# A change to a kernel

A Trainium2 kernel in raw Bass. Each change is traced through the code before it is run; then its result is given, and at the end why.

## The inputs

From the reference program:

~~~python
D_MODEL = 1024
BATCH = 1
SEQ = 256
DEPTH = 2
MIX_WIDTH = D_MODEL
HEAD_DIM = 64
ATTN_WIDTH = D_MODEL // 2
N_Q_HEADS = ATTN_WIDTH // HEAD_DIM
N_KV_HEADS = N_Q_HEADS // 4
KV_WIDTH = N_KV_HEADS * HEAD_DIM
WINDOW = 128
BLOCK = 128
ROPE_THETA = 500000.0
ROPE_DIM = HEAD_DIM // 4
CONV_WIDTH = D_MODEL // 4
CONV_K = 3
POOL_WIDTH = D_MODEL // 4
POOL_WINDOWS = (2, 4, 8, 16)
POOL_GROUP = POOL_WIDTH // len(POOL_WINDOWS)
IN_WIDTH = ATTN_WIDTH + 2 * KV_WIDTH + 3 * CONV_WIDTH + POOL_WIDTH
IN_SPLITS = (ATTN_WIDTH,
             ATTN_WIDTH + KV_WIDTH,
             ATTN_WIDTH + 2 * KV_WIDTH,
             ATTN_WIDTH + 2 * KV_WIDTH + CONV_WIDTH,
             ATTN_WIDTH + 2 * KV_WIDTH + 2 * CONV_WIDTH,
             ATTN_WIDTH + 2 * KV_WIDTH + 3 * CONV_WIDTH)
PEER_HEADS = 8
PEER_NKEYS = 128
PEER_EXPERTS = PEER_NKEYS * PEER_NKEYS
PEER_QDIM = 256
PEER_TOPK = 16
PEER_CHUNK = 128
EPS = 1e-6
MASK_VALUE = -1e30
DEPTH_2 = 1
MIX_WIDTH_2 = D_MODEL
def setup_inputs(seed=0):
    out = dict(first_inputs(seed))
    for name, value in second_inputs(seed + 1).items():
        if name != "x":
            out[name + "_2"] = value
    return out
def setup_inputs(seed=0):
    import zlib
    import numpy as np
    out = dict(_drawn_inputs(seed))
    spreads = {}
    factors = {'norm1_g': 3.465,
     'norm2_g': 3.67,
     'q_norm_g': 8.0,
     'k_norm_g': 8.0,
     'attn_sink': 8.0,
     'mix_norm_w_2': 2.824,
     's5_lambda_re_2': 64.0,
     's5_lambda_im_2': 37.752,
     's5_log_dt_2': 38.032,
     's5_b_re_2': 52.384,
     's5_b_im_2': 52.056,
     's5_c_re_2': 54.224,
     's5_c_im_2': 52.008,
     'ssd_conv_b_2': 6.32,
     'ssd_d_2': 168.807,
     'ssd_norm_w_2': 4.289,
     'xa_norm_w_2': 8.0,
     'mem_norm_w_2': 8.0,
     'ffn_norm_w_2': 4.759,
     'ffn_conv_b_2': 33.946,
     'final_norm_w_2': 21.977}
    for name, (base, spread) in spreads.items():
        noise = np.random.default_rng([zlib.crc32(name.encode()), seed]).standard_normal(out[name].shape)
        drawn = base * np.exp(spread * noise) if base else spread * noise
        out[name] = __import__('jax').numpy.asarray(drawn.astype(out[name].dtype))
    for name, factor in factors.items():
        out[name] = (out[name] * factor).astype(out[name].dtype)
    return out
~~~

## The kernel

This version passes the check below. Parts that the changes do not touch are left out, as marked.

~~~python
import math
from contextlib import ExitStack
import concourse.bass as bass
from concourse import mybir
ALU = mybir.AluOpType
ACT = mybir.ActivationFunctionType
F32 = mybir.dt.float32
F32R = mybir.dt.float32r
I32 = mybir.dt.int32
U32 = mybir.dt.uint32
AX_X = mybir.AxisListType.X
P = 128
T = 256
TT = T // P
D = 1024
KD = D // P
# ... lines 17 to 20 left out
HIGHS = 4
# ... lines 22 to 26 left out
U_WQ, N_WQ = 72, 16
# ... lines 28 to 37 left out
AHEAD = 22
AHEAD_PICK = 11
# ... lines 40 to 60 left out
PRE = 3
def expert_unit(i):
    if i < 2 * AHEAD:
        return i if i < 2 else 2 * i - 2 - i % 2
    if i < 4 * AHEAD - 2:
        return 4 * ((i - 2 * AHEAD) // 2) + 4 + i % 2
    return i
def layer_stream(layer):
    first = layer * PER_LAYER
    units, place = [], {}
    for name, u, n in (("in", U_IN, N_IN), ("out", U_OUT, N_OUT), ("wq", U_WQ, N_WQ)):
# ... lines 72 to 78 left out
    after = (layer + 1) * PER_LAYER
    rest = [(after + U_ADA + i, i) for i in range(N_ADA)] + [(after + U_ADB + i, 16 + i) for i in range(N_ADB - HOISTED)]
    return own + rest if layer + 1 < DEPTH else own
PLACES = [layer_stream(layer) for layer in range(DEPTH)]
# ... lines 83 to 85 left out
STARTS = [sum(len(units) for units, _ in PLACES[:n]) for n in range(DEPTH + 1)]
# ... lines 87 to 90 left out
    def mark(self, ins, name):
        self.n[name] = self.n.get(name, 0) + 1
        ins.then_inc(self.sems(name), 1)
# ... lines 94 to 96 left out
    def wait(self, name, value):
        self.eng.wait_ge(self.sems(name), value)
def program(nc, wstream, consts, mixconst, crow, xT, memT, pos, vec2, s5b, s5c, wglu, wdt, out):
    ctx = ExitStack()
    with ctx:
# ... lines 102 to 114 left out
        HOT = nc.alloc_sbuf_tensor_at("one_hots", [P, HIGHS, D], F32, offset=-(-nc.sbuf_base // 32) * 32)
        RING_HI = sb("ring_hi", [P, HIGHS, D], F32R)
# ... lines 117 to 119 left out
        CST = sb("consts_sb", [P, C_COLS])
# ... lines 121 to 124 left out
        RS = sb("rstd", [P, 3, T])
# ... lines 126 to 128 left out
        J = sb("routes", [P, 3, T])
        PS = ctx.enter_context(nc.psum_tensor("banks", [P, 8, 512], F32))
        SPILL = nc.dram_tensor("spill", (DEPTH, AHEAD, P, 512), F32, kind="Internal").ap()
        CROW_KEPT = nc.dram_tensor("c_row_kept", (P, D), F32, kind="Internal").ap()
        RAW = [RS[:, 0:2, :].rearrange("p a t -> p (a t)"), PK[:, 0:512], J[:, 0:2, :].rearrange("p a t -> p (a t)")]
# ... lines 134 to 138 left out
        def S(name):
            if name not in named:
                named[name] = pools[0][len(named)]
            return named[name]
# ... lines 143 to 156 left out
        iota = CST[:, C_IOTA:C_IOTA + P]
# ... lines 158 to 189 left out
        class Tiles:
            def __init__(self):
                self.n = 0
            def bank(self, pe):
                return self.bank_after(pe, "bank_emptied")
# ... lines 195 to 214 left out
        def parts_of(u):
            return RING_HI[:, u % HIGHS, :], RING_LO[:, u % SLOTS, :]
# ... lines 217 to 246 left out
        def split_high(act, u, fresh):
            arrived(act.eng, u)
            if not fresh:
                act.eng.wait_ge(units_used, u - HIGHS + 1)
            act.mark(act.eng.activation(RING_HI[:, u % HIGHS, :], RING[:, u % SLOTS, :], ACT.Copy), "high")
        def split_low(v, u, n):
            v.wait("high", n + 1)
            v.mark(v.eng.tensor_tensor(RING_LO[:, u % SLOTS, :], RING[:, u % SLOTS, :],
                                       RING_HI[:, u % HIGHS, :].bitcast(F32), ALU.subtract), "split")
        def operand_high(act, hi, full, n, ready, name):
            for k in range(n):
                act.wait(ready, k + 1)
                act.mark(act.eng.activation(hi[:, k, :], full[:, k, :], ACT.Copy), name)
        def operand_low(v, lo, full, hi, n, name, done):
            for k in range(n):
                v.wait(name, k + 1)
                v.mark(v.eng.tensor_tensor(lo[:, k, :], full[:, k, :], hi[:, k, :].bitcast(F32), ALU.subtract), done)
# ... lines 264 to 276 left out
        def norm_inverse(v, width, name, bank=1):
            v.wait(name + "_sum", 1)
            v(nc.vector.tensor_scalar(RS[:, 0, :], PS[:, bank, 0:T], 1.0 / width, EPS, ALU.mult, ALU.add),
              name + "_var")
            v(nc.vector.reciprocal(RS[:, 1, :], RS[:, 0, :]), name + "_inverse")
        def norm_root(act, name):
            act.wait(name + "_inverse", 1)
            act(nc.scalar.activation(RS[:, 2, :], RS[:, 1, :], ACT.Sqrt), name + "_rstd")
        def norm_apply(v, dst, src, gain, shift, name):
            v.wait(name + "_rstd", 1)
            v(nc.vector.tensor_tensor(dst, src, RS[:, 2:3, :].to_broadcast([P, KD, T]), ALU.mult),
# ... lines 288 to 312 left out
        def spread_rstd(pe):
            pe.wait_ge(S("x_rstd"), 1)
            for tt in range(TT):
                mm = pe.matmul(PS[:, 0, tt * P:(tt + 1) * P], RT[:, 2 + tt:3 + tt].to_broadcast([P, P]), ident,
# ... lines 317 to 321 left out
        def flow_low(v, dst, shift, k):
            v.wait("h_high", k + 1)
            if shift is None:
                i = nc.vector.tensor_tensor(H_LO[:, k, :], dst[:, k, :], H_HI[:, k, :].bitcast(F32), ALU.subtract)
            else:
                i = nc.vector.scalar_tensor_tensor(H_LO[:, k, :], dst[:, k, :], col(shift, k),
                                                   H_HI[:, k, :].bitcast(F32), ALU.add, ALU.subtract)
# ... lines 329 to 336 left out
        def high_flow(act, src, shift):
            for k in range(KD):
                act.wait("h_scaled", k + 1)
                if shift is None:
                    i = nc.scalar.activation(H_HI[:, k, :], src[:, k, :], ACT.Copy)
# ... lines 342 to 373 left out
        with nc.Block() as block:
# ... lines 375 to 406 left out
            def _(sc):
# ... lines 408 to 419 left out
                for u in range(PRE):
                    split_high(act, u, True)
# ... lines 422 to 461 left out
        for layer in range(DEPTH):
            S_IN, S_OUT, S_WQ, S_EXP = (STARTS[layer] + PLACES[layer][1][n] for n in ("in", "out", "wq", "exp"))
            S_END = S_EXP + N_EXP
# ... lines 465 to 486 left out
            with nc.Block() as block:
# ... lines 488 to 661 left out
                def _(sc):
                    act = Steps(sc, S)
                    high_flow(act, H, MOD[:, 0:8])
                    def next_high(i):
                        split_high(act, S_IN + i, False)
                    def drain(i):
                        sc.wait_ge(units_used, used(S_IN + i))
                        src = PS[:, 2 + i % 3, 0:T]
                        if i < VALUES:
                            gain = L_KG if i == 0 else L_QG
                            act.mark(sc.activation(QSQ[:, i, :], src, ACT.Square), "qk_squares")
                            act.mark(sc.activation(Z[:, i, :], src, ACT.Copy, scale=LV[:, gain:gain + 1]), "z_copied")
                        elif i in (POOLED, POOLED + 1):
                            act.mark(sc.activation(PU[:, i - POOLED, 8:8 + T], src, ACT.Copy), "z_copied")
                        else:
                            act.mark(sc.activation(Z[:, i, :], src, ACT.Copy), "z_copied")
# ... lines 678 to 687 left out
                    def probs_copy(hh):
                        act.wait("probs_turned", hh + 1)
                        act.mark(sc.activation(PT[:, hh, :, :].rearrange("p a b -> p (a b)"), PS[:, 6 + hh % 2, :],
                                               ACT.Copy), "probs_taken")
                    def attended_high(j):
                        act.wait("attended", j + 1)
                        act.mark(sc.activation(MIX_HI[:, j, :], PS[:, j % 2, 0:T], ACT.Copy), "mix_high")
                    split_high(act, S_IN + PRE, True)
# ... lines 696 to 714 left out
                    act.mark(sc.activation(VP[:, :, 0, 0:64], vt[:, :, 0, :], ACT.Copy), "v_padded")
                    act.mark(sc.activation(VP[:, :, 1, 64:128], vt[:, :, 1, :], ACT.Copy), "v_padded")
# ... lines 717 to 728 left out
                    split_high(act, S_OUT, False)
# ... lines 730 to 735 left out
                    split_high(act, S_OUT + 1, False)
# ... lines 737 to 739 left out
                    split_high(act, S_OUT + 2, False)
# ... lines 741 to 744 left out
                    for i in range(2):
                        act.mark(sc.activation(MIX_HI[:, 6 + i, :], PS[:, 5, i * T:(i + 1) * T], ACT.Copy,
                                               scale=LV[:, L_PSC + i:L_PSC + i + 1]), "pool_high")
                    for i in range(2):
                        act.wait("conv_mixed", i + 1)
                        act.mark(sc.activation(MIX_HI[:, 4 + i, :], MIX[:, 4 + i, :], ACT.Copy), "conv_high")
                    attended_high(3)
                    split_high(act, S_OUT + 3, False)
                    for i in range(N_OUT):
                        if i + HIGHS < N_OUT + PRE:
                            split_high(act, S_OUT + i + HIGHS, False)
# ... lines 756 to 759 left out
                def _(dve):
# ... lines 761 to 784 left out
                    def maxes(j):
# ... lines 786 to 790 left out
                        v.mark(dve.tensor_tensor(ESK[:, o], LV[:, s], MX[:, o], ALU.subtract), "maxes")
                    def probabilities(j):
# ... lines 793 to 797 left out
                        v.mark(dve.tensor_tensor(SC[:, o, :], SC[:, o, :], SUM[:, o].unsqueeze(2).to_broadcast([P, 4, T]),
                                                 ALU.mult), "probs")
                    def attended_low(j):
                        v.wait("mix_high", j + 1)
                        v.mark(dve.tensor_tensor(MIX_LO[:, j, :], PS[:, j % 2, 0:T], MIX_HI[:, j, :].bitcast(F32),
                                                 ALU.subtract), "mix_low")
# ... lines 804 to 811 left out
                    v.mark(dve.tensor_copy(KEY_ROWS.rearrange("p t (h d) -> p t h d", h=2),
                                           QI[:, 16:20].rearrange("p (h t) -> p t h", t=2).unsqueeze(3)
                                           .to_broadcast([P, 2, 2, 64])), "key_rstd")
# ... lines 815 to 858 left out
                    v.mark(dve.tensor_tensor(PL, PL, PU[:, :, 8:8 + T], ALU.subtract), "pooled")
# ... lines 860 to 879 left out
                    for i in range(2):
                        v.mark(dve.scalar_tensor_tensor(MIX_LO[:, 6 + i, :], PS[:, 5, i * T:(i + 1) * T],
                                                        LV[:, L_PSC + i:L_PSC + i + 1], MIX_HI[:, 6 + i, :].bitcast(F32),
                                                        ALU.mult, ALU.subtract), "pool_low")
# ... lines 884 to 886 left out
                    for i in range(2):
                        v.wait("conv_high", i + 1)
                        v.mark(dve.tensor_tensor(MIX_LO[:, 4 + i, :], MIX[:, 4 + i, :], MIX_HI[:, 4 + i, :].bitcast(F32),
                                                 ALU.subtract), "conv_low")
# ... lines 891 to 899 left out
                                                        X[:, i, :], ALU.mult, ALU.add), "x_mixed")
                        if i + HIGHS < N_OUT + PRE:
                            split_low(v, S_OUT + i + HIGHS, N_IN + i + HIGHS - PRE)
                        modulation(12 + 3 * i // 2, 12 + 3 * (i + 1) // 2)
                    if layer == 0:
                        v.wait("modulated", N_LATE)
                        v(dve.tensor_tensor(MOD[:, 24:40], MOD[:, 24:40], LV[:, L_BADA + 24:L_BADA + 40], ALU.add), "mod")
                        v(dve.tensor_scalar(S1G[:, 8:16], MOD[:, 32:40], 1.0, None, ALU.add), "mod")
                        v(dve.tensor_tensor(S1G[:, 8:16], S1G[:, 8:16], LV[:, L_N2:L_N2 + 8], ALU.mult), "mod")
                    token_inverse(v)
                    v.wait("x_mixed", N_OUT)
                    v.wait("rstd_spread", 1)
            end_of_block()
            a = Arena()
            Q = a(16, T)
            KS = a(32, P)
            V16 = a(32, 16)
            I16 = a(32, 16, dt=U32)
            I16F = a(32, 16)
            CAND = a(16, 16, 16)
            TOP = a(16, 16)
            POS, PA, PB = a(16, 16, dt=U32), a(16, 16, dt=U32), a(16, 16, dt=U32)
            AF, BF = a(T), a(T)
            OH = a(T, 16)
            SEL = a(2, T)
            GT = a(16, 16)
            GS = a(16)
# ... lines 927 to 939 stand in the diff
                    stream(sp, S_WQ + SLOTS, S_EXP)
                    def spill(p):
                        sp.wait_ge(S("ahead_gelu"), p + 1)
                        sp.dma_start(SPILL[layer, p], STAGE[:, p % 2, :]).then_inc(spilled[p % 2], 16)
                    for i in range(2 * AHEAD + SLOTS):
                        stream(sp, S_EXP + i, S_EXP + i + 1)
                        if i >= SLOTS + 3 and i % 2:
                            spill((i - SLOTS - 3) // 2)
                        if i == 2 * AHEAD:
                            for p in range(2):
                                sp.wait_ge(spilled[p], kept + 16)
                                if p == 1:
                                    sp.wait_ge(S("keys_copied"), 8)
                                sp.dma_start(RAW[p], SPILL[layer, p]).then_inc(S(f"reloaded{p}"), 16)
                    spill(AHEAD - 1)
                    for p in range(2):
                        sp.wait_ge(S(f"reloaded{p}"), 16)
                @block.tensor
                def _(pe):
                    tiles = Tiles()
                    tiles.n = PRE
                    def keys(h):
                        pe.wait_ge(S("q_copied"), 2 * h + 2)
                        if h >= 2:
                            pe.wait_ge(S("keys_copied"), h - 1)
                        for m in range(4):
                            tt, half = m // 2, m % 2
# ... lines 967 to 970 left out
                    for h in range(1, 8):
                        for i in range(PRE if h == 1 else 2 * h, 2 * h + 2):
                            b = tiles.bank_after(pe, "q_copied")
# ... lines 974 to 976 left out
                    keys(7)
                    tiles.n = 0
                    def ahead():
                        for p in range(AHEAD):
                            if p >= 2:
                                pe.wait_ge(S("ahead_gelu"), p - 1)
                            for e in range(2):
                                u = S_EXP + 2 * p + e
                                arrived(pe, u)
                                if p + e == 0:
                                    pe.wait_ge(S("h_whole"), KD)
                                for k in range(KD):
                                    mm = pe.matmul(PS[:, 6 + p % 2, e * T:(e + 1) * T],
                                                   RING[:, u % SLOTS, k * P:(k + 1) * P], H32[:, k, :],
                                                   start=(k == 0), stop=(k == KD - 1))
                                    if k == KD - 1:
                                        mm.then_inc(units_used, 1)
                                    yield
                    first = ahead()
                    for _ in range(2 * KD * AHEAD_PICK):
                        next(first)
                    for i in range(3):
                        pe.wait_ge(S("by_tile"), i + 1)
                        b = tiles.bank(pe)
                        for tt in range(TT):
                            mm = pe.transpose(PS[:, b, tt * P:(tt + 1) * P], PICK[:, i, tt * P:(tt + 1) * P], ident)
# ... lines 1003 to 1016 stand in the diff
                        pass
                @block.scalar
                def _(sc):
                    act = Steps(sc, S)
                    high_flow(act, H32, MOD[:, 24:32])
                    split_high(act, S_WQ + PRE, True)
                    for k in range(KD):
                        act.wait("h_low", k + 1)
                        act.mark(sc.activation(H32[:, k, :], H32[:, k, :], ACT.Identity, bias=col(MOD[:, 24:32], k)),
                                 "h_whole")
                    nxt = Drain(sc)
                    def keys(h):
                        act.wait("key_scored", h + 1)
                        act.mark(sc.activation(KS[:, 4 * h:4 * h + 4, :].rearrange("p a b -> p (a b)"),
                                               PS[:, h % 2, :], ACT.Copy), "keys_copied")
                    for i in range(N_WQ):
                        sc.wait_ge(units_used, used(S_WQ + i))
                        act.mark(sc.activation(Q[:, i, :], PS[:, nxt(), 0:T], ACT.Copy), "q_copied")
                        if i + HIGHS < N_WQ:
                            split_high(act, S_WQ + i + HIGHS, False)
                        if i % 2 and i >= 3:
                            keys(i // 2 - 1)
                    keys(7)
                    nxt.n = 0
                    def ahead_gelu(p):
                        sc.wait_ge(units_used, used(S_EXP + 2 * p + 1))
                        if p >= 2:
                            sc.wait_ge(spilled[p % 2], kept + 16 * (p // 2))
                        act.mark(sc.activation(STAGE[:, p % 2, :], PS[:, 6 + p % 2, :], ACT.Gelu), "ahead_gelu")
                    def by_tile(i, src):
                        act.wait("routed", i + 1)
                        act.mark(sc.activation(PICK[:, i, :].rearrange("p (t h k) -> p h t k", h=8, t=TT),
                                               src.rearrange("p (h t k) -> p h t k", h=8, t=TT), ACT.Copy),
                                 "by_tile")
                    for p in range(6):
                        ahead_gelu(p)
                    act.wait("centred", 1)
                    act(sc.activation(GT, GT, ACT.Exp), "gate_exp")
                    for p in range(6, 9):
                        ahead_gelu(p)
                    by_tile(0, SEL[:, 0, :])
                    for p in range(9, AHEAD_PICK):
                        ahead_gelu(p)
                    by_tile(1, SEL[:, 1, :])
# ... lines 1061 to 1077 stand in the diff
                    act.wait("g_copied", GROUPS)
# ... lines 1079 to 1089 stand in the diff
                    norm_flow(v, H32, S1G[:, 8:16], MOD[:, 24:32])
                    split_low(v, S_WQ + PRE, 0)
                    def top16(rows, src, val, idx):
                        for half in range(2):
                            o = slice(8 * half, 8 * half + 8)
                            for r in rows:
                                v.mark(dve.max(val[:, r, o], src(r)), "top")
                            v.wait("top", v.n["top"])
                            for r in rows:
                                v.mark(dve.max_index(idx[:, r, o], val[:, r, o], src(r)), "top")
                            if half == 0:
                                for r in rows:
                                    v.mark(dve.match_replace(src(r), val[:, r, o], src(r), -3e38), "top")
                            v.wait("top", v.n["top"])
                    for h in range(8):
                        for i in (2 * h, 2 * h + 1):
                            if i + HIGHS < N_WQ:
                                split_low(v, S_WQ + i + HIGHS, i + HIGHS - PRE)
                        if h >= 1:
                            v.wait("keys_copied", h)
                            top16(range(4 * h - 4, 4 * h), lambda r: KS[:, r, :], V16, I16)
                    v.wait("keys_copied", 8)
                    top16(range(28, 32), lambda r: KS[:, r, :], V16, I16)
                    v(dve.tensor_copy(I16F, I16), "pick")
                    pair = V16.rearrange("p (g h) k -> p g h k", h=2)
                    v(dve.tensor_tensor(CAND, pair[:, :, 0, :].unsqueeze(3).to_broadcast([P, 16, 16, 16]),
                                        pair[:, :, 1, :].unsqueeze(2).to_broadcast([P, 16, 16, 16]), ALU.add), "pick")
                    flat = CAND.rearrange("p g i j -> p g (i j)")
                    top16(range(16), lambda r: flat[:, r, :], TOP, POS)
                    v(dve.tensor_tensor(GT, TOP, TOP[:, :, 0:1].to_broadcast([P, 16, 16]), ALU.subtract), "centred")
                    v(dve.tensor_scalar(PA, POS, 4, None, ALU.logical_shift_right), "pick")
                    v(dve.tensor_scalar(PB, POS, 15, None, ALU.bitwise_and), "pick")
                    ipair = I16F.rearrange("p (g h) k -> p g h k", h=2)
                    for n, (pi, pf) in enumerate(((PA, AF), (PB, BF))):
                        v(dve.tensor_copy(pf, pi.rearrange("p a b -> p (a b)")), "pick")
                        v(dve.tensor_tensor(OH, pf.unsqueeze(2).to_broadcast([P, T, 16]),
                                            iota16.unsqueeze(1).to_broadcast([P, T, 16]), ALU.is_equal), "pick")
                        oh4 = OH.rearrange("p (g k) j -> p g k j", g=16)
                        v(dve.tensor_tensor(oh4, oh4, ipair[:, :, n, :].unsqueeze(2).to_broadcast([P, 16, 16, 16]),
                                            ALU.mult), "pick")
                        v(dve.tensor_reduce(SEL[:, n, :], OH, AX_X, ALU.add), "routed")
                    v.wait("gate_exp", 1)
# ... lines 1132 to 1145 stand in the diff
                    v.wait("split", highs + PRE)
            end_of_block()
            with nc.Block() as block:
                E, E_LO, E_HI = WK[:, :, 0:512], WK_LO[:, :, 0:512], WK_LO[:, :, 512:1024]
                CROWX = AR[:, 0:D]
                ADAX = [AR[:, D * (b + 1):D * (b + 2)] for b in range(4)]
                Y = AR[:, P * T - 2 * D:P * T].rearrange("p (a d) -> p a d", a=TT)
                hoisted = hoisted_units(layer)
                @block.sync
                def _(sp):
                    def reload(p):
                        if p >= 3:
                            sp.wait_ge(S("weighted"), p - 2)
                        sp.wait_ge(spilled[p % 2], kept + 16 * (p // 2 + 1))
                        sp.dma_start(RAW[p % 3], SPILL[layer, p]).then_inc(S(f"reloaded{p % 3}"), 16)
                    reload(2)
                    def hoist(k):
                        if k == 0:
                            sp.wait_ge(S("weighted"), 10)
                            sp.dma_start(CROWX, CROW_KEPT).then_inc(S("c_row"), 16)
                        if 0 <= k < len(hoisted):
                            if k >= 4:
                                sp.wait_ge(S("hoisted"), k - 3)
                            sp.dma_start(ADAX[k % 4], wstream[hoisted[k][0]]).then_inc(S(f"ada{k % 4}"), 16)
                    k = 0
                    for i in range(V0 + SLOTS, N_EXP + SLOTS):
                        stream(sp, S_EXP + i, S_EXP + i + 1)
                        if i < 4 * AHEAD + 2:
                            if i > V0 + SLOTS and i % 2:
                                reload((i - V0 - SLOTS - 1) // 2 + 3)
                                if i > V0 + SLOTS + 20:
# ... lines 1177 to 1186 left out
                def _(pe):
                    def made_before(pe, i, r):
                        if i >= V0 + PRE or i < V0:
                            pe.wait_ge(S("split"), r * SLOTS + (i + 1 - V0 - PRE))
                    def first_product(i, r, bank):
                        for e in range(2):
                            made_before(pe, i + e, r)
                            unit_product(pe, PS[:, bank, e * T:(e + 1) * T], S_EXP + i + e, H_HI, H_LO)\
                                .then_inc(units_used, 1)
                    def second_product(i, r, s, j, first=False, last=False):
                        pe.wait_ge(S("gated"), j + 1)
                        for e in range(2):
                            made_before(pe, i + e, r)
                            o = slice(e * T, (e + 1) * T)
                            unit_wide(pe, S_EXP + i + e, E_HI[:, s, o], E_LO[:, s, o], first and e == 0,
                                      last and e == 1, "y_bank" if last and e == 1 else None)\
                                .then_inc(units_used, 1)
                    def step(r, q, gelu=True):
                        j = r * 2 + q
                        if gelu:
                            pe.wait_ge(S("gelu_done"), j - AHEAD)
                        first_product(2 + 4 * q, r, 1 - q)
                        second_product(4 + 4 * q, r, q, j)
                    for p in range(AHEAD - 1):
                        second_product(V0 + 2 * p, 0, p % 2, p, first=(p == 0))
                    step(AHEAD // 2 - 1, 1, False)
                    step(AHEAD // 2, 0, False)
                    step(AHEAD // 2, 1)
                    with pe.Fori(AHEAD // 2 + 1, 31) as r:
# ... lines 1216 to 1232 left out
                def _(sc):
                    def high(i, r):
                        u = S_EXP + i
                        sc.wait_ge(loaded[u % SLOTS], 16 * (u // SLOTS + 1) + 16 * r)
                        sc.wait_ge(units_used, r * SLOTS + (u - HIGHS + 1))
                        sc.activation(RING_HI[:, u % HIGHS, :], RING[:, u % SLOTS, :], ACT.Copy)\
                            .then_inc(S("high"), 1)
                    def e_high(j, s):
                        sc.wait_ge(S("weighted"), j + 1)
                        sc.activation(E_HI[:, s, :], E[:, s, :], ACT.Copy).then_inc(S("e_high"), 1)
                    def step(r, q):
                        j, i = r * 2 + q, 4 * q
                        high(2 + i, r)
                        sc.wait_ge(units_used, r * SLOTS + (S_EXP + i))
# ... lines 1247 to 1251 left out
                    for p in range(AHEAD - 1):
                        if p == PRE // 2:
                            for q in range(2):
                                sc.wait_ge(spilled[q], kept + 16 * (AHEAD // 2))
                        if 2 * p >= PRE:
                            high(V0 + 2 * p, 0)
                        if 2 * p + 1 >= PRE:
                            high(V0 + 2 * p + 1, 0)
                        e_high(p, p % 2)
                    high(4 * AHEAD - 2, 0)
                    high(4 * AHEAD - 1, 0)
                    high(4 * AHEAD, 0)
                    e_high(AHEAD - 1, 1)
                    high(4 * AHEAD + 1, 0)
                    with sc.Fori(AHEAD // 2, 31) as r:
# ... lines 1267 to 1270 left out
                    sc.wait_ge(units_used, S_EXP + 252)
# ... lines 1272 to 1279 left out
                    for n in range(2):
                        for tt in range(TT):
# ... lines 1282 to 1285 left out
                            act.mark(sc.activation(Y[:, tt, n * 512:(n + 1) * 512], PS[:, 4 + 2 * tt + n, :], ACT.Copy),
# ... lines 1287 to 1294 left out
                def _(dve):
                    def low(i, r):
                        u = S_EXP + i
                        dve.wait_ge(S("high"), r * SLOTS + (i + 1 - V0 - PRE))
                        dve.tensor_tensor(RING_LO[:, u % SLOTS, :], RING[:, u % SLOTS, :],
                                          RING_HI[:, u % HIGHS, :].bitcast(F32), ALU.subtract).then_inc(S("split"), 1)
                    def weight_ahead(p):
                        if p >= 2:
                            dve.wait_ge(S(f"reloaded{p % 3}"), 16 * (p // 3 + p % 3 // 2))
                        if p >= 2:
                            dve.wait_ge(units_used, used(S_EXP + V0 + 2 * (p - 2) + 1))
# ... lines 1306 to 1308 left out
                    def weight(j, s):
                        dve.wait_ge(S("gelu_done"), j + 1 - AHEAD)
# ... lines 1311 to 1313 left out
                    def rest(j, s):
                        dve.wait_ge(S("e_high"), j + 1)
                        dve.tensor_tensor(E_LO[:, s, :], E[:, s, :], E_HI[:, s, :].bitcast(F32), ALU.subtract)\
                            .then_inc(S("gated"), 1)
# ... lines 1318 to 1335 left out
                    for p in range(AHEAD - 1):
                        if p:
                            if 2 * p >= PRE:
                                low(V0 + 2 * p, 0)
                            low(V0 + 2 * p + 1, 0)
# ... lines 1341 to 1343 left out
                    low(4 * AHEAD - 2, 0)
                    weight_ahead(AHEAD - 1)
                    low(4 * AHEAD - 1, 0)
                    low(4 * AHEAD, 0)
                    rest(AHEAD - 1, 1)
                    low(4 * AHEAD + 1, 0)
                    modulate(AHEAD - 1)
                    for r in range(AHEAD // 2, 31):
# ... lines 1352 to 1418 left out
        with nc.Block() as block:
# ... lines 1420 to 1427 left out
            def _(pe):
# ... lines 1429 to 1469 left out
                def rows(n):
# ... lines 1471 to 1477 left out
                    for m in range(4):
                        h = 4 * (n % 3) + m
                        mm = pe.matmul(PS[:, 5 - 5 * (n % 2), m * P:(m + 1) * P],
                                       DA[:, c, h:h + 1].to_broadcast([P, P]), tri, start=True, stop=True)
# ... lines 1482 to 1541 left out
                pe.wait_ge(S("bank_emptied"), tiles.n)
# ... lines 1543 to 1567 left out
            def _(sc):
# ... lines 1569 to 1576 left out
                def drain(i):
                    sc.wait_ge(units_used, used(I_IN + i))
                    src = PS[:, 2 + i % 3, 0:T]
                    if i < FIRST_C:
                        act.mark(sc.activation(ZU[:, i, :], src, ACT.Copy), "drained")
                    elif i < FIRST_Z:
                        c = CHANNELS[i - FIRST_C]
                        sc.activation(XP[:, c, 3:3 + T], src, ACT.Copy)
                        act.mark(sc.activation(XC[:, c, :], src, ACT.Copy, scale=V2[:, W_CW + 42 + c:W_CW + 43 + c]),
                                 "drained")
                    else:
                        act.mark(sc.activation(ZU[:, i - FIRST_Z + 2, :], src, ACT.Silu), "drained")
                        if i >= N_IN2 - HIGHS:
                            split_high(act, I_OUT + i - (N_IN2 - HIGHS), True)
                def fold(j0, j1):
                    for j in range(j0, j1):
                        sc.activation(CRF[:, j, :], SCM[:, 0, j, :], ACT.Copy, scale=C8[11][:, j:j + 1])
                        act.mark(sc.activation(CRI[:, j, :], SCM[:, 0, j, :], ACT.Copy, scale=C8[12][:, j:j + 1]),
# ... lines 1595 to 1598 left out
                act(sc.activation(TAB[:, :, 2, :], TAB[:, :, 0, :], ACT.Copy, scale=-1.0), "table_negated")
# ... lines 1600 to 1641 left out
                act(sc.activation(RS[:, 2, :], RS[:, 1, :], ACT.Sqrt), "ssd_rstd")
                act.wait("bank_emptied", at["ssd_y"])
                for f in range(2):
                    act.wait("glu", f + 1)
                    act.mark(sc.activation(MIX[:, f, :], PS[:, 2 + (at["ssd_y"] + f) % 4, 0:T], ACT.Sigmoid),
                             "bank_emptied")
                act.wait("mixed", 8)
                act(sc.activation(MIX_HI2[:, 0:2, :], MIX[:, 0:2, :], ACT.Copy), "mix_high")
                act(sc.activation(RT[:, 0:1], EPS_COL, ACT.Sqrt), "root_table")
                for i in range(8):
                    if i + HIGHS < 8 + PRE:
                        split_high(act, I_OUT + i + HIGHS, False)
# ... lines 1654 to 1656 left out
            def _(dve):
# ... lines 1658 to 1674 left out
                for k in range(8):
                    r = 2 ** k
                    src = TAB[:, :, 0:2, 0:r]
                    ck = RED2[:, k, :].unsqueeze(2).unsqueeze(3).to_broadcast([P, 8, 2, r])
                    sk = RED[:, k, :].unsqueeze(2).unsqueeze(3).to_broadcast([P, 8, 2, r])
                    v.mark(dve.tensor_tensor(CKU[:, :, :, 0:r], src, ck, ALU.mult), "s5")
                    v(dve.tensor_tensor(SKU[:, :, :, 0:r], src, sk, ALU.mult), "s5")
                    v.mark(dve.tensor_tensor(TAB[:, :, 0, r:2 * r], CKU[:, :, 0, 0:r], SKU[:, :, 1, 0:r], ALU.subtract),
# ... lines 1683 to 1700 left out
                tt_(fim, fim, t0, ALU.subtract)
# ... lines 1702 to 1705 left out
                def fold(j0, j1):
                    for j in range(j0, j1):
# ... lines 1708 to 1710 left out
                        v(dve.scalar_tensor_tensor(SCM[:, 1, j, :], SCM[:, 1, j, :], nfre[:, j:j + 1], CRI[:, j, :],
                                                   ALU.mult, ALU.subtract), "s5")
                v.wait("dt_raw", 1)
                raw = S1.rearrange("p (a b) -> p a b", a=2)
                v(dve.tensor_tensor(raw, PS[:, 5, 0:24].rearrange("p (a b) -> p a b", a=2),
                                    V2[:, W_DTB:W_DTB + 12].unsqueeze(1).to_broadcast([P, 2, 12]), ALU.add),
# ... lines 1717 to 1735 left out
                v(dve.tensor_tensor(DA, DTM, NEGA.unsqueeze(1).to_broadcast([P, 2, 12]), ALU.mult), "da")
                def scan(j):
# ... lines 1738 to 1742 left out
                    decay = mag[:, j:j + 1].to_broadcast([P, T])
# ... lines 1744 to 1749 left out
                def segment(n):
                    v.wait("rows", n + 1)
                    c = n // 3
                    for m in range(4):
                        h = 4 * (n % 3) + m
                        v.mark(dve.scalar_tensor_tensor(SEG[:, c, h, :], PS[:, 5 - 5 * (n % 2), m * P:(m + 1) * P],
                                                        ACS[:, c, h:h + 1], causal, ALU.subtract, ALU.add), "segs")
# ... lines 1757 to 1768 left out
                v(dve.tensor_tensor(DEC, LAST[:, 0, :], ACS[:, 0, :], ALU.subtract), "decay_in")
# ... lines 1770 to 1797 left out
                nxt = Drain(dve)
                for g in range(4):
                    v.wait("cb", g + 1)
                    v(dve.tensor_copy(CB[:, g, :], PS[:, nxt(), 0:384]), "bank_emptied")
                v.wait("seg_exp", 1)
                for g in range(4):
                    hs = slice(3 * g, 3 * g + 3)
                    for c, o in ((0, 0), (1, T)):
                        v.mark(dve.tensor_tensor(M[:, hs, o:o + P], SEG[:, c, hs, :],
                                                 CB[:, g:g + 1, o:o + P].to_broadcast([P, 3, P]), ALU.mult), "decayed")
# ... lines 1808 to 1814 left out
                for s in range(TT):
                    for n, m in ((0, 4), (4, 2)):
                        v.wait("x_turned", 2 * s + n // 4 + 1)
                        b = nxt()
                        src = PS[:, b, 0:m * P].rearrange("p (i h d) -> p i h d", i=m, h=2)
                        for q in range(2):
                            hsl = slice(2 * n + q, 2 * (n + m) + q - 1, 2)
                            i = dve.tensor_tensor(XD[:, s, hsl, 64 * q:64 * q + 64], src[:, :, q, :],
                                                  DTM[:, s, hsl].unsqueeze(2).to_broadcast([P, m, 64]), ALU.mult)
                            v.mark(i, "x_dt" if q == 0 else "bank_emptied")
# ... lines 1825 to 1829 left out
                for i in range(6):
                    v.wait("ssd_y", i + 1)
                    v(dve.scalar_tensor_tensor(MIX[:, 2 + i, :], XC[:, i, :], V2[:, W_SD + i:W_SD + i + 1],
                                               PS[:, nxt(), 0:T], ALU.mult, ALU.add), "bank_emptied")
# ... lines 1834 to 1836 left out
                for i in range(6):
                    v(dve.scalar_tensor_tensor(MIX[:, 2 + i, :], MIX[:, 2 + i, :], V2[:, W_SN + i:W_SN + i + 1],
                                               RS[:, 2, :], ALU.mult, ALU.mult), "mixed")
# ... lines 1840 to 1842 left out
                v.mark(dve.tensor_tensor(MIX_LO[:, 2:8, :], MIX[:, 2:8, :], MIX_HI2[:, 2:8, :].bitcast(F32),
                                         ALU.subtract), "mix_low")
                v.wait("bank_emptied", at["ssd_y"] + 2)
                for f in range(2):
                    nxt()
                    v.mark(dve.tensor_tensor(MIX[:, f, :], MIX[:, f, :], UY[:, f, :], ALU.mult), "mixed")
                v.n["bank_emptied"] = nxt.n
                v.wait("mix_high", 1)
                v.mark(dve.tensor_tensor(MIX_LO[:, 0:2, :], MIX[:, 0:2, :], MIX_HI2[:, 0:2, :].bitcast(F32),
                                         ALU.subtract), "mix_low")
                for i in range(8):
                    dve.wait_ge(units_used, used(I_OUT + i))
                    v.mark(dve.tensor_tensor(X[:, i, :], PS[:, nxt(), 0:T], X[:, i, :], ALU.add), "x_mixed")
# ... lines 1856 to 1871 left out
        with nc.Block() as block:
# ... lines 1873 to 1877 left out
            def _(pe):
# ... lines 1879 to 1885 left out
                pe.wait_ge(S("bank_emptied"), 16)
# ... lines 1887 to 1914 left out
                for c in range(8):
                    b = tiles.bank(pe)
                    pe.wait_ge(S("bank_emptied"), 16 + c // 2 + 1)
# ... lines 1918 to 1925 left out
            def _(sc):
# ... lines 1927 to 1930 left out
                split_high(act, I_XQ + PRE, True)
                norm_root(act, "mem")
                operand_high(act, MN_HI, MN, KD, "mem_applied", "mem_high")
                nxt = Drain(sc)
                for i in range(16):
                    sc.wait_ge(units_used, used(I_XQ + i))
                    dst = QX[:, i, :] if i < 8 else KX[:, i - 8, :]
                    act.mark(sc.activation(dst, PS[:, nxt(), 0:T], ACT.Copy), "bank_emptied")
                    split_high(act, I_XQ + i + HIGHS, False)
                for k in range(HIGHS, 8 + HIGHS):
                    split_high(act, I_XV + k, False)
                sc.wait_ge(units_used, used(I_XV + 7))
                for n in range(4):
                    act.mark(sc.activation(VX[:, n // 2, (n % 2) * 512:(n % 2 + 1) * 512], PS[:, 4 + n, :], ACT.Copy),
# ... lines 1945 to 1951 left out
                for c in range(8):
                    act.wait("bank_emptied", 20 + c + 1)
                    act.mark(sc.activation(OX_HI[:, c, :], OX[:, c, :], ACT.Copy), "o_high")
                act(sc.activation(RT[:, 0:1], EPS_COL, ACT.Sqrt), "root_table")
                for i in range(8):
                    if i + HIGHS < 8 + PRE:
                        split_high(act, I_XO + i + HIGHS, False)
# ... lines 1959 to 1961 left out
            def _(dve):
# ... lines 1963 to 1976 left out
                for h in range(4):
                    v.wait("exps", 2 * h + 2)
                    v(dve.reciprocal(SUM[:, 2 * h:2 * h + 2], SUM[:, 2 * h:2 * h + 2]), "inverse")
                    v(dve.tensor_tensor(EX[:, 2 * h:2 * h + 2, :], EX[:, 2 * h:2 * h + 2, :],
                                        SUM[:, 2 * h:2 * h + 2].unsqueeze(2).to_broadcast([P, 2, T]), ALU.mult), "probs")
                nxt = Drain(dve)
                nxt.n = 16
                v.n["bank_emptied"] = 16
                for h in range(4):
                    v.wait("probs_turned", h + 1)
                    v(dve.tensor_copy(PTX[:, h, :, :].rearrange("p a b -> p (a b)"), PS[:, nxt(), :]), "bank_emptied")
                for c in range(8):
                    v.wait("attended", c + 1)
                    v(dve.tensor_copy(OX[:, c, :], PS[:, nxt(), 0:T]), "bank_emptied")
                operand_low(v, OX_LO, OX, OX_HI, 8, "o_high", "o_low")
                for i in range(8):
                    dve.wait_ge(units_used, used(I_XO + i))
                    v.mark(dve.tensor_tensor(X[:, i, :], PS[:, nxt(), 0:T], X[:, i, :], ALU.add), "x_mixed")
# ... lines 1995 to 2004 left out
        with nc.Block() as block:
# ... lines 2006 to 2044 left out
            def _(sc):
                act = Steps(sc, S)
                high_flow(act, H, None)
                split_high(act, I_FFN + PRE, True)
                act.wait("cleared", 1)
                for f in range(N_FF):
# ... lines 2051 to 2053 left out
                    act.mark(sc.activation(GP[:, f % 2, 2:2 + T], PS[:, 2 + f % 2, 0:T], ACT.Copy), "g_copied")
# ... lines 2055 to 2057 left out
                    if 3 * f + 4 < 3 * N_FF:
                        split_high(act, I_FFN + 3 * f + 4, False)
                    act.wait("hidden", f + 1)
                    act.mark(sc.activation(F_HI[:, f % 2, :], F[:, f % 2, :], ACT.Copy), "hidden_high")
                    for i in (5, 6):
                        if 3 * f + i < 3 * N_FF:
                            split_high(act, I_FFN + 3 * f + i, False)
# ... lines 2065 to 2069 left out
            def _(dve):
# ... lines 2071 to 2073 left out
                for f in range(N_FF):
                    s = f % 2
                    v.wait("g_copied", f + 1)
# ... lines 2077 to 2090 left out
                    v.mark(dve.tensor_tensor(F_LO[:, s, :], F[:, s, :], F_HI[:, s, :].bitcast(F32), ALU.subtract),
# ... lines 2092 to 2136 left out
def kernel(**inputs):
# ... lines 2138 to 2149 left out
    for l in range(DEPTH):
# ... lines 2151 to 2173 left out
        ws[b + U_WQ:b + U_WQ + N_WQ] = tiles(g["peer_wq"][l])
# ... lines 2175 to 2241 left out
~~~

## The check

Each version is built for the chip and then run in the instruction-level simulator with its race detector on. The run must end, and the outputs must be finite and agree with the reference within bounds. A version can fail by a data race, a semaphore race, a deadlock, NaN or inf, wrong values, a read of memory that it has not written, or a refusal by the build. The simulator fills memory that was never written with NaN and refuses most reads of bytes that still belong to an earlier tile.

## Change 1, to the kernel above

~~~diff
--- before.py
+++ after.py
@@ -927,13 +927,18 @@
             PICK = a(3, T)
             G = AR[:, :].rearrange("p (i t) -> p i t", i=P)
             HOTS, GROUPS = HIGHS - 1, T // 4
+            HALVES = 2 * GROUPS
             V0 = 2 * AHEAD
             slot_of = [(S_EXP + V0 + q) % HIGHS for q in range(HIGHS)]
-            hots = [HOT[:, slot_of[(q - GROUPS) % HOTS], :].rearrange("p (m t i) -> p m t i", m=2, t=4) for q in range(HOTS)]
+            slots = [slot_of[(q - HALVES) % HOTS] for q in range(HOTS)]
+            hots = [HOT[:, q, :].rearrange("p (m t i) -> p m t i", m=4, t=2) for q in slots]
+            hots_r = [RING_HI[:, q, :].rearrange("p (m t i) -> p m t i", m=4, t=2) for q in slots]
+            GATE_LOW, GATE_HIGH = RS[:, 2, :], RING_HI[:, slots[0], 0:T]
+            IOTA_BANK = PS[:, 5, 0:P]
             STAGE = HOT[:, slot_of[HIGHS - 1], :].rearrange("p (s c) -> p s c", s=2)
             kept = 16 * (AHEAD // 2) * layer
             def ahead_by(g):
-                return KD + KD * (2 * (AHEAD - AHEAD_PICK) - 1) * (g + 1) // GROUPS
+                return KD + KD * (2 * (AHEAD - AHEAD_PICK) - 1) * (g + 1) // HALVES
             with nc.Block() as block:
                 @block.sync
                 def _(sp):
@@ -1003,14 +1008,20 @@
                         mm.then_inc(S("routes_turned"), 1)
                     for _ in range(KD):
                         next(first)
-                    for g in range(GROUPS):
+                    for g in range(HALVES):
+                        if g % 2 == 0:
+                            pe.wait_ge(S("low_gated"), g // 2 + 1)
                         pe.wait_ge(S("gated"), g + 1)
-                        if g >= 4:
-                            pe.wait_ge(S("g_copied"), g - 3)
-                        for t in range(4):
-                            mm = pe.matmul(PS[:, g % 4, t * P:(t + 1) * P], hots[g % HOTS][:, 0, t, :],
-                                           hots[g % HOTS][:, 1, t, :], start=True, stop=True)
-                        mm.then_inc(S("g_made"), 1)
+                        if g >= 8 and g % 2 == 0:
+                            pe.wait_ge(S("g_copied"), g // 2 - 3)
+                        for t in range(2):
+                            o = (2 * (g % 2) + t) * P
+                            dst = PS[:, g // 2 % 4, o:o + P]
+                            pe.matmul(dst, hots_r[g % HOTS][:, 0, t, :], hots_r[g % HOTS][:, 2, t, :],
+                                      start=True, stop=False)
+                            mm = pe.matmul(dst, hots_r[g % HOTS][:, 0, t, :], hots_r[g % HOTS][:, 3, t, :],
+                                           start=False, stop=True)
+                        mm.then_inc(S("half_made"), 1)
                         for _ in range(ahead_by(g) - (ahead_by(g - 1) if g else KD)):
                             next(first)
                     for _ in first:
@@ -1061,17 +1072,21 @@
                     by_tile(2, GT.rearrange("p a b -> p (a b)"))
                     for i in range(3):
                         act.wait("routes_turned", i + 1)
-                        act.mark(sc.activation(J[:, i, :], PS[:, nxt(), 0:T], ACT.Copy), "bank_emptied")
+                        b = nxt()
+                        if i == 2:
+                            act.mark(sc.activation(GATE_HIGH, PS[:, b, 0:T], ACT.Copy), "gate_high")
+                        act.mark(sc.activation(J[:, i, :], PS[:, b, 0:T], ACT.Copy), "bank_emptied")
                     p = AHEAD_PICK
                     for g in range(GROUPS):
-                        act.wait("g_made", g + 1)
+                        act.wait("half_made", 2 * g + 2)
                         act.mark(sc.activation(G[:, :, 4 * g:4 * g + 4],
                                                PS[:, g % 4, :].rearrange("p (t i) -> p i t", t=4), ACT.Copy), "g_copied")
-                        if ahead_by(g) >= 2 * KD * (p + 1 - AHEAD_PICK):
+                        if ahead_by(2 * g + 1) >= 2 * KD * (p + 1 - AHEAD_PICK):
                             ahead_gelu(p)
                             p += 1
-                        if g >= GROUPS - PRE:
-                            split_high(act, S_EXP + V0 + g - (GROUPS - PRE), True)
+                        for q in range(PRE):
+                            if (HALVES - PRE + q) // 2 == g:
+                                split_high(act, S_EXP + V0 + q, True)
                     while p < AHEAD:
                         ahead_gelu(p)
                         p += 1
@@ -1079,11 +1094,17 @@
                     act.wait("ahead_gelu", AHEAD)
                 @block.gpsimd
                 def _(pool):
-                    for g in range(GROUPS):
+                    pool.wait_ge(S("gate_low"), 1)
+                    for g in range(HALVES):
                         pool.wait_ge(S("one_hots"), g + 1)
-                        pool.tensor_tensor(hots[g % HOTS][:, 1], hots[g % HOTS][:, 1],
-                                           J[:, 2, 4 * g:4 * g + 4].unsqueeze(2).to_broadcast([P, 4, P]),
-                                           ALU.mult).then_inc(S("gated"), 1)
+                        plain = hots[g % HOTS][:, 1]
+                        i = pool.tensor_tensor(hots_r[g % HOTS][:, 2], plain,
+                                               J[:, 2, 2 * g:2 * g + 2].unsqueeze(2).to_broadcast([P, 2, P]), ALU.mult)
+                        if g % 2:
+                            i = pool.tensor_tensor(hots_r[g % HOTS][:, 3], plain,
+                                                   GATE_LOW[:, 2 * g:2 * g + 2].unsqueeze(2).to_broadcast([P, 2, P]),
+                                                   ALU.mult)
+                        i.then_inc(S("gated"), 1)
                 @block.vector
                 def _(dve):
                     v = Steps(dve, S)
@@ -1132,14 +1153,22 @@
                     v(dve.tensor_reduce(GS, GT, AX_X, ALU.add), "gate")
                     v(dve.reciprocal(GS, GS), "gate")
                     v(dve.tensor_tensor(GT, GT, GS.unsqueeze(2).to_broadcast([P, 16, 16]), ALU.mult), "routed")
+                    v.wait("q_copied", N_WQ)
+                    v(dve.tensor_copy(IOTA_BANK, iota), "iota_banked")
                     v.wait("bank_emptied", 3)
-                    for g in range(GROUPS):
+                    v(dve.tensor_tensor(GATE_LOW, J[:, 2, :], GATE_HIGH.bitcast(F32), ALU.subtract), "gate_low")
+                    for g in range(HALVES):
                         if g >= HOTS:
-                            v.wait("g_made", g - HOTS + 1)
-                        v.mark(dve.tensor_tensor(hots[g % HOTS], J[:, 0:2, 4 * g:4 * g + 4].unsqueeze(3)
-                                                 .to_broadcast([P, 2, 4, P]),
-                                                 iota.unsqueeze(1).unsqueeze(1).to_broadcast([P, 2, 4, P]),
+                            v.wait("half_made", g - HOTS + 1)
+                        v.mark(dve.tensor_tensor(hots_r[g % HOTS][:, 0:2], J[:, 0:2, 2 * g:2 * g + 2].unsqueeze(3)
+                                                 .to_broadcast([P, 2, 2, P]),
+                                                 IOTA_BANK.unsqueeze(1).unsqueeze(1).to_broadcast([P, 2, 2, P]),
                                                  ALU.is_equal), "one_hots")
+                        if g % 2 == 0:
+                            v.wait("one_hots", g + 1)
+                            v.mark(dve.tensor_tensor(hots_r[g % HOTS][:, 3], hots[g % HOTS][:, 1],
+                                                     GATE_LOW[:, 2 * g:2 * g + 2].unsqueeze(2).to_broadcast([P, 2, P]),
+                                                     ALU.mult), "low_gated")
                     highs = N_WQ - PRE
                     for q in range(PRE):
                         split_low(v, S_EXP + V0 + q, highs + q)
~~~

### Trace

1. The diff, in order.
- Names: `HALVES` = 128. `hots` and `hots_r` view three of the four 4 KiB slots as (m=4, t=2, i=128), F32 and F32R. `GATE_LOW` = `RS[:, 2, :]`, `GATE_HIGH` = 256 columns of slot `slots[0]`, `IOTA_BANK` = bank 5. `ahead_by` divides by 128.
- PE: 128 half groups, two F32R matmuls per token; waits on `low_gated`, `gated`, `g_copied`; increments `half_made`.
- ACT: an extra copy into `GATE_HIGH`; waits `half_made`; new placing of `split_high`.
- Pool: writes m=2, and on odd halves m=3.
- DVE: copies iota to bank 5, forms `GATE_LOW`, writes m=0..1, and on even halves m=3.

2. Shapes. A slot is D = 1024 = 4·2·128 elements. `hots_r[...][:, 0:2]` is [P,2,2,128]. `J[:, 0:2, 2g:2g+2]` broadcasts to it, and so does iota. At g=127 the columns are 254:256, inside T. Pool operands are [P,2,128] throughout. All shapes agree.

3. Does `HOT` alias `RING_HI`? `HOT` is placed at the rounded `sbuf_base`, and `RING_HI` is the next tensor through `sb`, with the same shape. The old code chose its slots to end just before `split_high` writes the same slot numbers, which fits an alias. The change needs it, since `plain = hots[...][:, 1]` reads bytes written as `hots_r[...][:, 0:2]`. The allocation rule of `sb` is in left-out lines; the printed offset and the slot arithmetic support the alias.

4. Slot rotation. `slots[q] = slot_of[(q - 128) % 3]`, so q=0,1,2 give slot_of[1], [2], [0]. Half 125 has index 2, slot_of[0]; half 126 uses slot_of[1]; half 127 uses slot_of[2]. ACT tests `(125 + q) // 2 == g`: q=0 at g=62, q=1 and q=2 at g=63. At g=62 ACT has waited `half_made` ≥ 126, so half 125 is read. At g=63 it has waited 128. Each split overwrites a slot after its last PE read; DVE and Pool reads precede that PE read through `gated` and `low_gated`. `STAGE` keeps slot_of[3], outside the three.

5. Reuse inside the loop. DVE at g=3 waits `half_made` ≥ 1, at g=64 ≥ 62, at g=127 ≥ 125: each is the completion of half g-3, the former user. Pool writes m=2 or m=3 only after `one_hots` ≥ g+1, which follows that wait. No write precedes the old reader.

6. Who writes m=3, and does PE wait for it? Even g: DVE waits its own `one_hots` g+1, reads `plain`, writes m=3, and increments `low_gated`; g=0 gives 1, g=64 gives 33, g=126 gives 64. PE waits `g // 2 + 1` = 1, 33, 64. Odd g: Pool writes m=2, then m=3, and only the second carries `gated`. Could that increment leave m=2 unfinished? The Trainium skill's GPSIMD Engine Reference says each core starts the next instruction after finishing its share, and completion needs all eight cores with writes landed. Completion of the second therefore covers the first share of every core. The second Pool operation reads only m=1 and `GATE_LOW`, neither written by Pool, so the cross-core stale-read warning does not apply. On even g, DVE and Pool share the read of m=1 and write different m.

7. `GATE_HIGH`. Slot slot_of[1] may still serve a WQ unit? ACT has waited `units_used` for `S_WQ + 15` in its `q_copied` loop, so PE has read all WQ highs, and PE could start them only after the split. DVE reads `GATE_HIGH` after `bank_emptied` ≥ 3. The copy precedes the third J copy on ACT, whose queue the Trainium skill calls strict FIFO; the later instruction carries `bank_emptied`. FIFO alone is a start order, but the printed kernel relies on the same form at `XP` followed by a marked `XC`. Completion in order on ACT is the remaining assumption, a small one since both copies have equal size and route. DVE then overwrites these bytes at g=0 after `v(...)` on `gate_low`.

8. `GATE_LOW` in `RS[:, 2, :]`. `RAW[0]` covers `RS[:, 0:2, :]` only, so the reload DMA misses it. Pool waits `gate_low` ≥ 1 before its first trip. DVE itself reads it after `v(...)`. J is read by Pool behind `one_hots`, behind `bank_emptied`. The reload into J through `RAW[2]` is in the next block, after `end_of_block()`.

9. Bank 5. WQ tiles rotate over banks 2 to 5, as `2 + (... ) % 4` elsewhere shows. `v.wait("q_copied", N_WQ)` = 16 comes before the copy, so all drains are done. Routes start at `tiles.n = 0` with three tiles: banks 2, 3, 4. Keys use 0 and 1, group products `g // 2 % 4` 0 to 3, ahead 6 and 7. Nothing else meets DVE in bank 5. The `is_equal` has one PSUM tensor input, the other is SBUF, within the PSUM rule; the PSUM write is F32. Pool touches no PSUM.

10. Product banks. PE at g=8 returns to bank 0 and waits `g_copied` ≥ 1; g=64: bank 0, ≥ 29, and group 28 used bank 0; g=126: bank 3, ≥ 60, and group 59 used bank 3. ACT copies group g after `half_made` ≥ 2g+2, so PE has left that bank. Banks 2 and 3 are first reused at g=4 and 6, after all J copies. Accumulation: start then non-start into the same 128 columns, closed before the next `start=True`. That clears bits in the bank, not data, and no finished column accumulates again.

11. Values. One-hots are exact in F32R. m=2 is the gate rounded, m=3 the gate minus its rounding. If Pool and ACT round alike, the sum recovers the gate; a different Pool rounding would cost about one F32R step, a small error. `J[:, 2]` itself is full F32. The operands read by PE are all written as F32R, so a builder check on rounding finds nothing missing.

12. Deadlock. `ahead_by(127)` = 8 + 168 = 176 = 11·16, the rest of the generator. `ahead_by(2g+1)` = 8 + 168(2g+2)//128, equal to the old `ahead_by(g)`. Group 63 reaches the threshold 176. PE beginning pair p needs gelu p-2, whose threshold lies 16 steps back, about 12 halves; ACT needs only earlier halves to reach it. DVE at g waits half g-3 and PE waits DVE at g: no cycle. The even-half self wait follows its own increment.

13. Semaphores. `half_made`, `low_gated`, `gate_low`, `gate_high` and `iota_banked` each have one incrementing engine. Net growth is four names; the length of `pools` is left out. No SBUF is added.

14. Weighing. No fault follows from the printed lines. The riskiest new access is the write of one-hots and gate products into ring slots that `split_high` soon reclaims; `act.wait("half_made", 2 * g + 2)` with the `(HALVES - PRE + q) // 2` test closes it. Residual doubts are the semaphore pool and the legality of a Pool F32R output. The forecast is that the version passes.

Verdict before the run: it passes the check (chance of passing: 83 in 100).

### Result

The version read memory that it had not written, or went out of bounds.

~~~text
RuntimeError: Attempt to read data for sbuf tensor one_hots_52 (id: 13) accessed memory that's potentially conflicting with
  - ring_hi (line 103, 
~~~

## Trying a fix

The message refuses a read through `one_hots_52` (id 13), the tensor `HOT`, whose bytes conflict with `ring_hi`; the number 103 belongs to `ring_hi`'s line, and the text is cut there. Step 3 of the trace takes the overlap as usable, but the simulator refuses most reads of bytes under one tensor after a write under another. DVE writes m=0 and m=1 through `hots_r`, a view of `RING_HI`. Then DVE at even g, and Pool through `plain` at every g, read m=1 through `hots`, still a view of `HOT`. The changed output `hots_r[g % HOTS][:, 0:2]` set this off; formerly writer and readers all used `HOT`. The repair must read the same bytes through `RING_HI`, as F32. Changing the definition of `hots` mends both readers. `STAGE` is written and spilled through `HOT`, so it stays.

~~~diff
--- before.py
+++ after.py
@@ -932,5 +932,5 @@
             slot_of = [(S_EXP + V0 + q) % HIGHS for q in range(HIGHS)]
             slots = [slot_of[(q - HALVES) % HOTS] for q in range(HOTS)]
-            hots = [HOT[:, q, :].rearrange("p (m t i) -> p m t i", m=4, t=2) for q in slots]
+            hots = [RING_HI[:, q, :].bitcast(F32).rearrange("p (m t i) -> p m t i", m=4, t=2) for q in slots]
             hots_r = [RING_HI[:, q, :].rearrange("p (m t i) -> p m t i", m=4, t=2) for q in slots]
             GATE_LOW, GATE_HIGH = RS[:, 2, :], RING_HI[:, slots[0], 0:T]
~~~

Both plain reads now name the tensor that wrote the bytes, with the `bitcast(F32)` form already used in `split_low`, so the ownership refusal should go. Addresses, shapes, counts and space are unchanged. `STAGE` keeps its separate slot. What the first fault may hide is a race over the unmarked first Pool write on odd halves or a rounding difference. The slot and semaphore arithmetic holds, so a pass is likely. Chance of passing: 85 in 100.

The patched version passed the check.

The run confirms that reading m=1 through `RING_HI` ends the refusal, and no second fault showed; the patched version was not run on a chip. The allocation rule of `sb` is in left-out lines, so the equal base of the two tensors is inferred. With it, the patch is a rename that quiets the check and gives up nothing. "The repair must read the same bytes through `RING_HI`" is too strong: PE reads only m=0, 2 and 3, so a separate write of m=1 through `HOT` would also match its readers.

## Why change 1 failed

The deciding rule is the check's own: most reads are refused while their bytes belong to another tensor's write, the reads through `hots` among them. Waits do not lift it. Before the change, the one-hots were written, gated and multiplied through `hots` alone, so each read used the writer's name.

On a chip, the likely equal base of the two tensors means that the failing version would read the right, ordered bytes, so only the checker objects. Neither version's chip behaviour was run.

The trace in hindsight. Step 3 saw that "`plain = hots[...][:, 1]` reads bytes written as `hots_r[...][:, 0:2]`" and used this only to support the alias. It did not hold that pair of names against the check's text, although the diff prints both names on one slot.

Steps 4 to 6 then checked order only, and step 6 passed over the same DVE read. Step 14's "No fault follows from the printed lines" is false, since the check's text and the two names in the diff give the refusal. It ranked reclaiming the slots as the riskiest access, although that is a write after reads with waits in place. The counts in steps 10 and 12 hold on recount, and the pass of the patched version, which moves no wait, agrees with them.

To carry over. When a change moves a write or a read from one of two overlapping tensors to the other, list every read of those bytes and check that it uses the writer's tensor, with a bitcast if the dtype differs. Correct waits do not satisfy this simulator's ownership rule.
